# A change to a kernel

A Trainium2 kernel in Tile. Each change is traced through the code before it is run; then its result is given, and at the end why.

## The inputs

From the reference program:

~~~python
D_MODEL = 1024
BATCH = 1
SEQ = 1024
DEPTH = 1
DEC_BATCH = 1
DEC_SEQ = 1024
PAST_LEN = 128
N_META = 16
GRID_W = 64
HEAD_DIM = 64
N_Q_HEADS = 8
N_KV_HEADS = 2
ATTN_WIDTH = N_Q_HEADS * HEAD_DIM
KV_WIDTH = N_KV_HEADS * HEAD_DIM
LRU_WIDTH = D_MODEL - ATTN_WIDTH
LRU_BLOCKS = 8
LRU_BLOCK_W = LRU_WIDTH // LRU_BLOCKS
IN_WIDTH = ATTN_WIDTH + 2 * KV_WIDTH + 2 * LRU_WIDTH
CONV_W = 4
CONV_LEFT = 2
LRU_C = 8.0
ROPE_AXIS_DIM = HEAD_DIM // 2
ROPE_THETA = 10000.0
Q_BLOCK = 128
FFN_HIDDEN = -(-8 * D_MODEL // (3 * 256)) * 256
EPS = 1e-6
kernel_name = "hymba_griffin_axial_gqa_encoder"
_drawn_inputs = setup_inputs
def setup_inputs(seed: int = 0) -> dict:
    key = jax.random.key(seed)
    ks = jax.random.split(key, 24)
    f32 = jnp.float32
    nrm = lambda k, shape, scale: scale * jax.random.normal(k, shape, f32)
    gain = lambda k, shape: 1.0 + 0.02 * jax.random.normal(k, shape, f32)
    u = jax.random.uniform(ks[14], (DEPTH, 2, LRU_WIDTH), f32, minval=0.9, maxval=0.999)
    s = u ** (1.0 / LRU_C)
    lru_lam = jnp.log(s) - jnp.log1p(-s)
    return {
        "x_prompt": jax.random.normal(ks[0], (BATCH, SEQ, D_MODEL), f32),
        "x_sample": jax.random.normal(ks[1], (DEC_BATCH, DEC_SEQ, D_MODEL), f32),
        "meta_tokens": nrm(ks[2], (N_META, D_MODEL), 1.0),
        "norm_mix_g": gain(ks[3], (DEPTH, D_MODEL)),
        "w_in": nrm(ks[4], (DEPTH, D_MODEL, IN_WIDTH), D_MODEL ** -0.5),
        "q_norm_g": gain(ks[5], (DEPTH, HEAD_DIM)),
        "k_norm_g": gain(ks[6], (DEPTH, HEAD_DIM)),
        "conv_w": nrm(ks[7], (DEPTH, CONV_W, LRU_WIDTH), CONV_W ** -0.5),
        "conv_b": nrm(ks[8], (DEPTH, LRU_WIDTH), 0.01),
        "lru_w_a": nrm(ks[9], (DEPTH, 2, LRU_BLOCKS, LRU_BLOCK_W, LRU_BLOCK_W), LRU_BLOCK_W ** -0.5),
        "lru_b_a": nrm(ks[10], (DEPTH, 2, LRU_WIDTH), 0.01),
        "lru_w_x": nrm(ks[11], (DEPTH, 2, LRU_BLOCKS, LRU_BLOCK_W, LRU_BLOCK_W), LRU_BLOCK_W ** -0.5),
        "lru_b_x": nrm(ks[12], (DEPTH, 2, LRU_WIDTH), 0.01),
        "lru_lam": lru_lam,
        "attn_out_g": gain(ks[15], (DEPTH, ATTN_WIDTH)),
        "lru_out_g": gain(ks[16], (DEPTH, LRU_WIDTH)),
        "w_out": nrm(ks[17], (DEPTH, D_MODEL, D_MODEL), D_MODEL ** -0.5),
        "norm_ffn_g": gain(ks[18], (DEPTH, D_MODEL)),
        "w_gate_up": nrm(ks[19], (DEPTH, D_MODEL, 2 * FFN_HIDDEN), D_MODEL ** -0.5),
        "w_down": nrm(ks[20], (DEPTH, FFN_HIDDEN, D_MODEL), FFN_HIDDEN ** -0.5),
        "final_norm_g": gain(ks[21], (D_MODEL,)),
    }
def setup_inputs(seed=0):
    import zlib
    import numpy as np
    out = dict(_drawn_inputs(seed))
    spreads = {}
    factors = {'q_norm_g': 4.66,
     'k_norm_g': 4.675,
     'lru_b_a': 21.95,
     'lru_b_x': 8.0,
     'attn_out_g': 14.993,
     'lru_out_g': 15.025,
     'norm_ffn_g': 5.18,
     'final_norm_g': 7.489}
    for name, (base, spread) in spreads.items():
        noise = np.random.default_rng([zlib.crc32(name.encode()), seed]).standard_normal(out[name].shape)
        drawn = base * np.exp(spread * noise) if base else spread * noise
        out[name] = __import__('jax').numpy.asarray(drawn.astype(out[name].dtype))
    for name, factor in factors.items():
        out[name] = (out[name] * factor).astype(out[name].dtype)
    return out
~~~

## The kernel

This version passes the check below. Parts that the changes do not touch are left out, as marked.

~~~python
from contextlib import ExitStack
import concourse.bass as bass
import concourse.tile as tile
from concourse import mybir
from concourse._compat import with_exitstack
from concourse.masks import make_identity
F32 = mybir.dt.float32
F32R = mybir.dt.float32r
AF = mybir.ActivationFunctionType
ALU = mybir.AluOpType
AX = mybir.AxisListType
PSUM = bass.MemoryType.PSUM
P = 128
D = 1024
KD = D // P
NT = 1024
TT = NT // P
# ... lines 18 to 20 left out
NH = 8
NKV = 2
LW = 512
CT = LW // P
# ... lines 25 to 39 left out
class Engine:
# ... lines 41 to 59 left out
    def __getattr__(self, op):
        fn = getattr(self.eng, op)
        def emit(*args, **kw):
# ... lines 63 to 68 left out
            ins = [a for a in aps if not any(a is o for o in aps[:1])]
# ... lines 70 to 101 left out
class Plan:
# ... lines 103 to 107 left out
        self.tiles = {}
        self.slots = {}
        self.last = {}
        self.bufs = {"rope_sm": 1, "_sm_": 4, "_ps_g_": 5, "_ps_d_": 3}
    @staticmethod
    def key(ap):
        dims = list(ap.ap)
        lo = ap.offset % dims[0][0] if dims[0][0] else ap.offset
        hi = lo + 1
# ... lines 117 to 155 left out
    def done(self, ins, outs, end):
# ... lines 157 to 174 left out
    def spawn(self, g, wait=0.0):
        self.tasks.append([self.now + wait, g])
        return g
# ... lines 178 to 195 left out
    def wait_for(self, cond):
        while not cond():
            self.idle()
# ... lines 199 to 204 left out
def hymba_kernel(ctx, tc, ins, outs, dbg=None):
# ... lines 206 to 210 left out
    spawn, tick, live, wait_for, finish, drain = (
        plan.spawn, plan.tick, plan.live, plan.wait_for, plan.finish, plan.drain)
    sb = ctx.enter_context(tc.tile_pool(name="sb", bufs=1))
    ctx.enter_context(tc.manual_schedule())
    def slot(tag, shape, dt=F32, name=None):
        return sb.tile(shape, dt, tag=tag, name=name or tag)
    def fv(ap):
        return ap.bitcast(F32)
    def dump(name, ap):
        if dbg is not None and name in dbg:
# ... lines 221 to 228 left out
    sm = ctx.enter_context(tc.tile_pool(name="sm", bufs=4))
# ... lines 230 to 240 left out
    g_att = sb.tile([P, CT], F32, name="g_att")
# ... lines 242 to 244 left out
    def bcast_rows(ap, n=P):
        return ap[None, :].to_broadcast([n, ap.shape[0]])
# ... lines 247 to 291 left out
        ab, e, t, t2, acc, mx = (w(i) for i in range(6))
# ... lines 293 to 315 left out
    class WStream:
# ... lines 317 to 333 left out
        def split(self, hi=None, lo=None):
# ... lines 335 to 339 left out
            hi = slot(f"wh{i % 2}", [P, 4, 256], F32R, name="whi") if hi is None else hi
            lo = slot(f"wl{i % 2}", [P, 4, 256], F32R, name="wlo") if lo is None else lo
# ... lines 342 to 364 left out
    def chain(*gs):
        for g in gs:
            yield from g
    S_Q = [f"s{i}" for i in range(4)]
    S_Z = [f"s{i}" for i in range(4, 8)]
    S_K, S_C, S_CH, S_CL, S_XIN, S_GW, S_GR = (f"s{i}" for i in range(10, 17))
    w_in = ins["w_in"][0]
    w_out = ins["w_out"][0]
    def norm_task(src, dst, g_b, n):
        ss = sm.tile([P, 1], F32, tag="ss", name="ss")
        act.activation(dst[:n], src[:n], AF.Square, accum_out=ss[:n])
        yield
        r = rstd(ss[:n], n, D)
        yield
        dve.scalar_tensor_tensor(dst[:n], src[:n], r[:n], g_b[:n], ALU.mult, ALU.mult)
    def trans_half(mk, xn, xs, c0, n, hf):
# ... lines 381 to 384 left out
        hi, lo = xs[hf][:, :, c0:c0 + n], xs[2 + hf][:, :, c0:c0 + n]
# ... lines 386 to 390 left out
        T.x = ins["x"][b]
        kv = [[(slice(0, 256), wcols(w_in, kh, 512, 256))] for kh in range(2)]
        items = []
        for ct in range(CT):
# ... lines 395 to 403 left out
        T.ws = WStream(items, lambda i: pool if i >= (4 if b else 2) else dve, True)
        T.xa, T.xb = (("XH0", "XL0"), ("XH1", "XL1"))[::1 if b == 0 else -1]
        T.xs = [None] * 4
        T.g = sm.tile([P, D], F32, tag="rope", name="gmix", bufs=1)
        T.xt = {}
        T.xn = {}
# ... lines 410 to 414 left out
        T.xt[t] = slot(XT_TAGS[t % 4], [P, D], name="xt")
        sync.dma_start(out=T.xt[t], in_=T.x[t * P:(t + 1) * P, :])
    def xnorm(T, t):
        T.xn[t] = slot(XN_TAGS[t % 4], [P, D], name="xn")
# ... lines 419 to 421 left out
    def xload_all(T, ts):
        for t in ts:
# ... lines 424 to 427 left out
            else:
                T.xn[t] = slot((S_CH, S_CL, "s2", "s3", None, None, S_XIN, S_GW)[t], [P, D], name="xn")
            sync.dma_start(out=T.xn[t], in_=T.x[t * P:(t + 1) * P, :])
    def xnorm_all(T, ts, mk):
        for t in ts:
            ss = sm.tile([P, 2], F32, tag="ssf", name="ssx")
            for hf in range(2):
                act.activation(mk([P, 512], "jk"), T.xn[t][:, hf * 512:hf * 512 + 512], AF.Square,
                               accum_out=ss[:, hf:hf + 1])
            yield
            pool.tensor_tensor(ss[:, 0:1], ss[:, 0:1], ss[:, 1:2], ALU.add)
            r = rstd(ss[:, 0:1], P, D)
# ... lines 440 to 442 left out
            T.xdone.add(t)
    def xtrans_all(T, hf, ts, mk, gap):
        for t in ts:
            while t not in T.xdone:
# ... lines 447 to 449 left out
    def p1(T, b):
        T.st = ExitStack()
        ps = T.ps = T.st.enter_context(tc.tile_pool(name="ps", bufs=1, space=PSUM))
        st = ExitStack()
        ps_a = st.enter_context(tc.tile_pool(name="ps_a", bufs=1, space=PSUM))
        T.tset, T.ti = (0, 1, 2), 0
# ... lines 456 to 466 left out
        T.bank, T.bank_t = bank, bank_t
# ... lines 468 to 470 left out
        ktok = slot(S_K, [P, TT, P], name="ktok")
        vst = slot("V", [P, TT, NKV, P], F32R, name="vst")
        qtok = []
        def norm_rope(ps, dst, C, S, nt, H, tmp, prev, done):
            n = nt * H * HD
            while live(*prev):
                yield
            xnn, sq = tmp(n)
            act.activation(sq.rearrange("p (t d) -> p t d", t=nt), ps, AF.Square)
            yield
            ss = sm.tile([P, nt * H], F32, tag=f"ssh{nt * H}", name="ssh")
            dve.tensor_reduce(ss.rearrange("p (t h) -> p t h", t=nt), sq.rearrange("p (t h d) -> p t h d", t=nt, d=HD),
                              AX.X, ALU.add)
# ... lines 484 to 491 left out
            done.append(1)
            while b == 0 and not T.rope_k:
# ... lines 494 to 510 left out
            dve.tensor_tensor(dst, dst, sq.rearrange("p (t d) -> p t d", t=nt), ALU.add)
            done.append(2)
# ... lines 513 to 522 left out
        def q_rope(qc, t, tmp):
            dst = qtok[t // 2][:, :, qc * 256:qc * 256 + 256]
            yield from norm_rope(dst, dst, ropeC["q"][:, t:t + 2, :], ropeS["q"][:, t:t + 2, :], 2, 4,
                                 tmp, [], r_done[(qc, t)])
        def q_ropes():
            while (0, 0) not in r_done or b == 0 and live(rp):
                yield
            yield from q_rope(0, 0, rope_tmp(lambda: slot(S_GR, [P, D], name="ropet")))
            while live(*lru_tasks):
                yield
            for qc, t in ((1, 0), (0, 2), (1, 2), (0, 4), (1, 4), (0, 6), (1, 6)):
                while (qc, t) not in r_done:
                    yield
                yield from q_rope(qc, t, rope_tmp(lambda: sm.tile([P, D], F32, tag="rope", name="ropet", bufs=1)))
                yield ROPE_GAP
        def kv_post(ps, t, nt, tmp, prev):
# ... lines 539 to 541 left out
            dve.tensor_tensor(vst[:, t:t + nt, :, HD:P], vs, fv(vst[:, t:t + nt, :, 0:HD]), ALU.subtract)
            yield from norm_rope(ps[:, :, 0:128], ktok[:, t:t + nt, :], ropeC["k"][:, t:t + nt, :],
                                 ropeS["k"][:, t:t + nt, :], nt, NKV, tmp, prev,
                                 r_done.setdefault(t, []))
        def kv_meta_post(kp):
# ... lines 547 to 549 left out
            dve.tensor_tensor(vmeta[:, :, HD:P], vs, fv(vmeta[:, :, 0:HD]), ALU.subtract)
            tmp = slot(S_Q[3], [P, 512], name="ropem")[:NM, 0:256]
            act.copy(tmp[:, 128:256], kp[:, 0:128])
            act.activation(tmp[:, 0:128], tmp[:, 128:256], AF.Square)
            yield
            ss = sm.tile([P, NKV], F32, tag="ssh2", name="ssh")
            dve.tensor_reduce(ss[:NM], tmp[:, 0:128].rearrange("p (h d) -> p h d", d=HD), AX.X, ALU.add)
# ... lines 557 to 571 left out
        def q_mm(qc, wbase, order, ready):
            banks = []
            for kh in range(2):
                wh, wl = ws.take(wbase + kh)
                for t in range(TT):
                    i = t // 2
                    if kh == 0 and t % 2 == 0:
                        ready(order[i])
                        banks.append(bank(order[i], [P, 2, 256], "qp"))
                    tok_half(banks[i][:, t % 2, :], NM + t * P, P, wh, wl, kh,
                             kh == 0 and t % 2 == 0, kh == 1 and t % 2 == 1)
                    if t % 2 == 1 and kh == 1:
                        if not qtok:
                            wait_for(lambda: CT - 1 in live_g)
                            qtok.extend(slot(S_Q[i], [P, 2, 512], name=f"qtok{i}") for i in range(4))
                        spawn(q_post(banks[i], t - 1, qc))
# ... lines 588 to 595 left out
        def xin_of(ct):
            if ct == len(xins) and ct < 2:
                xin = slot(("s0", S_XIN)[ct], [P, L + 4], name="xin")
                pool.memset(xin[:, 0:2], 0.0)
                pool.memset(xin[:, L + 2:L + 3], 0.0)
                xins.append(xin)
                css.append(slot(("s1", S_C)[ct], [P, L], name="c"))
            return xins[ct % 2]
        def lru_buffers():
# ... lines 605 to 608 left out
            gwr = B_["gwr"] = slot(S_GR, [P, 4, P], name="gwr")
# ... lines 610 to 612 left out
            B_["gwt"] = slot(S_GW, [P, 2, 4, P], F32R, name="gwt")
            gw_load(0)
        def gw_load(ct):
            for e in range(2):
                for i, nm in enumerate(("lru_w_a", "lru_w_x")):
                    sync.dma_start(
                        out=B_["gwr"][e * 64:(e + 1) * 64, 2 * i:2 * i + 2, e * 64:(e + 1) * 64],
                        in_=ins[nm][0, :, 2 * ct + e].rearrange("d i j -> i d j"))
        def gate_task(ct, d, c0, c1):
# ... lines 622 to 626 left out
            else:
                tr = ltr[cnt[0] % (5 if ct < CT - 1 else 3)]
                cnt[0] += 1
            a, v, w_ = la[:, o:o + n], lv[:, o:o + n], lw[:, o:o + n]
            for i, (dst, hb) in enumerate(((tr, hb_a), (v, hb_x))):
                while next_t() > 0.1:
# ... lines 633 to 640 left out
            dve.scalar_tensor_tensor(v, v, 1.0, css[ct % 2][:, c0:c1], ALU.add, ALU.mult)
# ... lines 642 to 644 left out
            dve.scalar_tensor_tensor(w_, w_, 1.0, tr, ALU.add, ALU.mult)
        def conv_task(ct):
            xin, cs = xins[ct % 2], css[ct % 2]
            dve.tensor_scalar(cs, xin[:, 0:L], convw[:, ct, 0:1], convb[:, ct:ct + 1], ALU.mult, ALU.add)
            dve.scalar_tensor_tensor(cs, xin[:, 1:1 + L], convw[:, ct, 1:2], cs, ALU.mult, ALU.add)
            yield
            dve.scalar_tensor_tensor(cs, xin[:, 2:2 + L], convw[:, ct, 2:3], cs, ALU.mult, ALU.add)
            dve.scalar_tensor_tensor(cs, xin[:, 3:3 + L], convw[:, ct, 3:4], cs, ALU.mult, ALU.add)
# ... lines 653 to 655 left out
        def lru_task(ct):
            while b == 0 and live(lr):
                yield
            live_c[ct] = spawn(conv_task(ct))
            while live(live_c[ct]) or T.n_g < ct:
                yield
            if ct == 0:
                while T.n_mm < 1 or b == 1 and live(T.after):
# ... lines 664 to 670 left out
            dve.tensor_tensor(gwt[:, 1], gwr, fv(gwt[:, 0]), ALU.subtract)
            if ct + 1 < CT:
                gw_load(ct + 1)
            dve.tensor_copy(ch, cs)
            dve.tensor_tensor(cl, cs, fv(ch), ALU.subtract)
            yield
            live_g[ct] = []
            for i, (d, c0, c1) in enumerate([(0, 0, NM), (0, NM, NM + 512), (0, NM + 512, L),
                                             (1, NM + 512, L), (1, NM, NM + 512)]):
                if ct and i == 0:
                    while ct - 1 not in live_f or live(live_f[ct - 1]):
                        yield
                if ct and i == 3:
                    while ct - 1 not in live_r or live(live_r[ct - 1]):
                        yield
                while ct == CT - 1 and i > 3 and live(live_g[ct][i - 3]):
                    yield
                live_g[ct].append(spawn(gate_task(ct, d, c0, c1)))
                if i:
                    yield
            while live(*live_g[ct]):
# ... lines 692 to 697 left out
            while ct == 0 and (T.n_kv == 0 or live(*r0_tasks)):
                yield
            rec = sm.tile([P, NT], F32, tag="rope", name="rec", bufs=1)
            mul = pool if ct < CT - 1 else dve
            def fwd():
                mul.tensor_tensor(lv[:, sf], lv[:, sf], lw[:, sf], ALU.mult)
                yield
                dve.tensor_tensor_scan(lv[:, 0:NM], la[:, 0:NM], lv[:, 0:NM], 0.0, ALU.mult, ALU.add)
                yield
                dve.tensor_tensor_scan(rec, la[:, NM:L], lv[:, NM:L], lv[:, NM - 1:NM], ALU.mult, ALU.add)
            def rev():
                yield
                mul.tensor_tensor(lv[:, sr], lv[:, sr], lw[:, sr], ALU.mult)
                yield
                dve.tensor_tensor_scan(lv[:, sr][:, ::-1], la[:, sr][:, ::-1], lv[:, sr][:, ::-1], 0.0,
                                       ALU.mult, ALU.add)
                yield
                (pool if ct < CT - 1 else dve).tensor_tensor(rec, rec, lv[:, sr], ALU.add)
            live_f[ct] = spawn(fwd())
            live_r[ct] = spawn(rev())
            yield
            while live(live_f[ct], live_r[ct], *live_z[ct]):
# ... lines 720 to 722 left out
        def gelu_task(ct, o, r0):
            t = z[ct][:, r0:r0 + 512]
            act.activation(t, o, AF.Square, scale=GELU_A ** 0.5)
            yield
            dve.scalar_tensor_tensor(t, t, 1.0, o, ALU.add, ALU.mult)
# ... lines 728 to 730 left out
            dve.scalar_tensor_tensor(t, t, 1.0, o, ALU.add, ALU.mult)
# ... lines 732 to 734 left out
        T.n_g = T.n_mm = T.n_kv = 0
        class LruMM:
# ... lines 737 to 757 left out
            def evac(self, ai):
# ... lines 759 to 763 left out
                if lin:
# ... lines 765 to 771 left out
                    if c1 == L:
                        lru_tasks.append(spawn(lru_task(ct)))
                else:
# ... lines 775 to 777 left out
                    live_z.setdefault(ct, []).append(spawn(gelu_task(ct, o, c0 - NM)))
# ... lines 779 to 793 left out
        def xm_task():
            xm = slot(S_C, [P, D], name="xm")
            sync.dma_start(out=xm[:NM], in_=ins["meta_tokens"])
            yield 6.0
            yield from norm_task(xm, xmn, T.g, NM)
# ... lines 799 to 801 left out
        def split_task(bufs):
            for hi, lo in bufs:
                ws.split(hi, lo)
                ws.load()
                yield
        def kv_mm(t, tag, w, tmp):
# ... lines 808 to 812 left out
            r_tasks.append(spawn(kv_post(kp, t, 1, lambda n: (tmp[:, 0], tmp[:, 1]), [])))
        if b == 0:
# ... lines 815 to 817 left out
            xmn = slot(S_GR, [P, D], name="xmn")
            second = (wx[:, 0], wx[:, 1]), (wx[:, 2], wx[:, 3])
            xm = spawn(xm_task(), 9.0)
            early = spawn(split_task(second), 12.0)
            setup = slot(S_Z[3], [P, 1024], name="setup")
            rp, lr = spawn(setup_rope(T, setup)), spawn(setup_lru(setup), 20.0)
            nx = T.nx
            for t in range(TT + 1):
                if t + 2 < TT:
                    nx.append(spawn(xnorm(T, t + 2)))
                if t < TT:
# ... lines 829 to 834 left out
                for hf in range(2):
                    if t < TT:
# ... lines 837 to 840 left out
                if t == 4:
                    finish(early, xm)
# ... lines 843 to 852 left out
            r_tasks.append(spawn(kv_meta_post(mp)))
        else:
            second = [tuple(slot(tag, [P, 4, 256], F32R, name="wkv") for tag in tags)
                      for tags in (("s6", "s7"), ("s3", "s5"))]
            early = spawn(split_task(second))
            mm0 = LruMM(0, first)
        mm0.rest(() if b == 0 else range(NPIN))
        if b == 1:
            finish(early)
            ktmp = sm.tile([P, 4, 2, P], F32, tag="rope", name="kropet", bufs=1)
            for t in range(TT):
# ... lines 864 to 868 left out
        T.n_kv = TT
        for ct in range(1, CT):
            LruMM(ct, (ws.take(2 + 2 * ct, False), ws.take(3 + 2 * ct, False))).rest()
        def z_task():
            while live(T.k_task):
                yield
            zw = T.zw = [slot(t, [P, CT, NT], F32R, name="zw") for t in T.xa]
            zs = T.zs = slot("wl0", [P, NT], name="zs")
            zq = slot("wh0", [P, NT], name="zq")
            for ct in range(CT):
                while live(lru_tasks[ct]):
                    yield
                act.mul(zw[0][:, ct], z[ct], g_lru[:, ct:ct + 1])
                act.activation(zs if ct == 0 else zq, z[ct], AF.Square)
                yield
                dve.scalar_tensor_tensor(zw[1][:, ct], z[ct], g_lru[:, ct:ct + 1], fv(zw[0][:, ct]),
                                         ALU.mult, ALU.subtract)
                if ct:
                    dve.tensor_tensor(zs, zs, zq, ALU.add)
                T.n_z = ct + 1
                yield
        def h_task():
            while live(T.k_task, *lru_tasks):
                yield
            T.h = slot("H", [P, TT, D], name="h")
            for t in range(TT):
                sync.dma_start(out=T.h[:, t, :], in_=T.x[t * P:(t + 1) * P, :])
        def k_prep():
            while T.n_g < CT:
                yield
            T.kh = kh_ = [slot(t, [P, L], F32R, name="kh") for t in (S_C, S_CH)]
            T.kl = kl_ = [slot(t, [P, L], F32R, name="kl") for t in (S_CL, S_GW)]
            tps = []
            for c0 in (0, 512, 1024):
                tp = bank(f"a{c0 // 512}", [P, 512], "ktp")
                tps.append(tp)
# ... lines 905 to 911 left out
            for i, tp in enumerate(tps):
                cc = slice(i * 512, min(i * 512 + 512, L))
                n = cc.stop - cc.start
                for v in range(NKV):
                    same = slice(v * HD, (v + 1) * HD)
                    act.copy(kh_[v][same, cc], tp[same, :n])
                    parts.append((v, same, slice((1 - v) * HD, (2 - v) * HD), cc, tp[same, :n]))
            for v, same, other, cc, src in parts:
                dve.tensor_tensor(kl_[v][same, cc], src, fv(kh_[v][same, cc]), ALU.subtract)
                sync.dma_start(out=fv(kh_[v][other, cc]), in_=fv(kh_[v][same, cc]))
                sync.dma_start(out=fv(kl_[v][other, cc]), in_=fv(kl_[v][same, cc]))
        T.n_z = 0
        T.ropes = spawn(q_ropes())
        def ready(o):
            if o[0] == "t":
                wait_for(lambda: T.n_g == CT)
            if o[0] == "d":
                finish(*live_z[CT - 1][int(o[1]):int(o[1]) + 1])
        for _ in q_mm(0, 10, ("a0", "a1", "d0", "a2"), ready):
            pass
        T.q1 = q_mm(1, 12, ("d1", "t0", "t1", "d0"), ready)
        for kh, t in T.q1:
            if t == 0:
                T.k_task = spawn(k_prep())
                spawn(h_task())
            if t == TT - 1:
                break
        T.z_task = spawn(z_task())
        finish(T.k_task)
        st.close()
        T.r_done = r_done
        T.vst, T.qtok = vst, qtok
    def attention(T, b):
        vst, qtok, kh_, kl_ = T.vst, T.qtok, T.kh, T.kl
        bank, bank_t = T.bank, T.bank_t
        T.tset = (0, 1)
        S = T.st.enter_context(tc.tile_pool(name="ps_s", bufs=1, space=PSUM)).tile([P, 3, 512], F32, name="S")
        dve.memset(S[:, 2, 346:348], NEG)
        n_op = [0]
        def out_block(aw, wt, t, c0, n, r):
            n_op[0] += 1
            op = bank("d0" if T.n_pv == 4 * NH and n_op[0] % 2 else "d1", [P, 512], "op")[:, :n]
            cs_ = slice(c0, c0 + n)
            for ct in range(CT):
                a_h, a_l = aw(ct)
                w_h, w_l = wt(ct)
                mm3(op, a_h, a_l, w_h, w_l, ct == 0, ct == CT - 1)
                if ct < CT - 1 and (n == 512 or ct == 1):
                    yield
            dve.scalar_tensor_tensor(T.h[:, t, cs_], op, r(), T.h[:, t, cs_], ALU.mult, ALU.add)
            yield True
        wl_t = {}
        def wl_raw(ck):
            raw = slot(f"wr{ck % 2}", [P, CT, 256], name="wlraw")
# ... lines 966 to 973 stand in the diff
                pool.tensor_tensor(lo[:, ct], raw[:, ct], fv(hi[:, ct]), ALU.subtract)
            wl_t[ck] = (hi, lo)
        def out_l():
            raws = [wl_raw(0), wl_raw(1)]
            while live(T.z_task):
                yield
            sp = bank("t2", [P, TT, 2], "sp")
            for t in range(TT):
                pe.matmul(sp[:, t, :], lhsT=T.zs[:, t * P:(t + 1) * P], rhs=ones2, start=True, stop=True)
            ssl = sm.tile([P, TT], F32, tag="ssl", name="ssl")
            dve.tensor_copy(ssl, sp[:, :, 0])
            rl = rstd(ssl, P, LW, TT)
            def splits(cks):
                for ck in cks:
                    yield from wl_split(ck, raws.pop(0))
                    if ck < 2:
                        raws.append(wl_raw(ck + 2))
            spawn(splits((0, 1)))
            for ck in range(4):
                while ck not in wl_t:
                    yield
                yield
                hi, lo = wl_t[ck]
                for t in range(TT):
                    yield from out_block(
                        lambda ct: (T.zw[0][:, ct, t * P:(t + 1) * P], T.zw[1][:, ct, t * P:(t + 1) * P]),
                        lambda ct: (hi[:, ct, :], lo[:, ct, :]), t, ck * 256, 256, lambda: rl[:, t:t + 1])
                    T.n_l += 1
                if ck < 2:
                    spawn(splits((ck + 2,)))
                if ck == 2:
                    T.wa_task = spawn(wa_task())
        pt_b = []
# ... lines 1007 to 1013 stand in the diff
            sync.dma_start(out=raw, in_=w_out[pr * 256:pr * 256 + 256, hf * 512:hf * 512 + 512].rearrange(
                "(k p) c -> p k c", p=P))
            return raw
        def wa_task():
            raws = [wa_raw(0), wa_raw(1)]
            for i in range(4):
                hf, pr = divmod(i, 2)
                while T.n_l < (3 * TT + 4, 4 * TT)[hf]:
                    yield
                cs = slice(hf * 512, hf * 512 + 512)
                act.copy(T.zw[0][:, 2 * pr:2 * pr + 2, cs], raws[i])
                yield
                for k, eng in enumerate((dve, pool)):
                    eng.tensor_tensor(T.zw[1][:, 2 * pr + k, cs], raws[i][:, k], fv(T.zw[0][:, 2 * pr + k, cs]), ALU.subtract)
                if i < 2:
                    raws.append(wa_raw(i + 2))
                yield
                T.n_wa = i + 1
        NSUB = 4 * NH * 2
        later = []
        def qs_prep(qb, pr):
            wait_for(lambda: len(T.r_done.get((pr // 2, qb * 2), "")) > 2)
            tp = bank("t2", [P, 256], "qtp")
            for s in range(2):
                pe.transpose(tp[:, s * P:(s + 1) * P], qtok[qb][:, s, pr * P:(pr + 1) * P], idf)
# ... lines 1039 to 1041 left out
            later.append(lambda: dve.tensor_tensor(e[64:128], tp[0:64], fv(e[0:64]), ALU.subtract))
            later.append(lambda: dve.tensor_tensor(o[0:64], tp[64:128], fv(o[64:128]), ALU.subtract))
# ... lines 1044 to 1046 left out
        def scores(j):
            hh, s = (j // 2) % NH, j % 2
# ... lines 1049 to 1053 left out
        def rowmax(j):
            m3 = sm.tile([P, 4], F32, tag="m3", name="m3")
# ... lines 1056 to 1059 left out
        def expo(j):
# ... lines 1061 to 1063 left out
            ssum = sm.tile([P, 1], F32, tag="ssum", name="ssum")
            act.activation(pt.rearrange("p (a b) -> p a b", a=3), S[:, :, :347], AF.Exp, bias=nm, accum_out=ssum)
            p_t[j] = (pt, ssum)
        def normalise(j):
            pt, ssum = p_t[j]
            r = sm.tile([P, 1], F32, tag="rsum", name="rsum")
            dve.reciprocal(r, ssum)
            pool.tensor_tensor(pt[:, :L], pt[:, :L], r.to_broadcast([P, L]), ALU.mult)
        def p_trans(j, part):
# ... lines 1073 to 1080 left out
            hi, lo = pt_b[u][:, 0, ks, cols], pt_b[u][:, 1, ks, cols]
            act.copy(hi, tp)
            later.append(lambda: dve.tensor_tensor(lo, tp, fv(hi), ALU.subtract))
        def p_trans_meta(hd):
# ... lines 1085 to 1089 left out
            later.append(lambda: dve.tensor_tensor(pt_m[:, u, 1, :], tp, fv(pt_m[:, u, 0, :]), ALU.subtract))
        at_t = {}
        def pv(hd):
            qb, hh = hd // NH, hd % NH
            u = hd % 2
            v = hh // 4
            if hh == 0:
                at_t[qb] = slot(("wh0", "s0", "s1", "s2")[qb], [P, CT, 256], name="attnT")
            o = bank("d0", [P, 256], "pvo")
            for k in range(TT):
                for s in range(2):
                    pe.matmul(o, lhsT=vst[:, k, v, :], rhs=pt_b[u][:, s, k, :], start=(k == 0 and s == 0), stop=False)
                if k == 3:
                    yield
            for s in range(2):
                pe.matmul(o, lhsT=vmeta[:, v, :], rhs=pt_m[:, u, s, :], start=False, stop=(s == 1))
            keep = slice((hh % 2) * HD, (hh % 2 + 1) * HD)
            other = slice((1 - hh % 2) * HD, (2 - hh % 2) * HD)
            dst = at_t[qb][keep, hh // 2, :]
            act.copy(dst, o[other])
            dve.tensor_tensor(dst, o[keep], dst, ALU.add)
# ... lines 1111 to 1135 stand in the diff
            def ra(s):
                if not rs:
                    sp = bank("t2", [P, 2, 2], "spa")
                    for i in range(2):
                        pe.matmul(sp[:, i, :], lhsT=at_t[qb][:, 0, i * P:(i + 1) * P], rhs=ones2, start=True, stop=True)
                    ssa = sm.tile([P, 2], F32, tag="ssa", name="ssa")
                    dve.tensor_copy(ssa, sp[:, :, 0])
                    rs.append(rstd(ssa, P, LW, 2))
                return rs[0][:, s:s + 1]
            for hf in range(2):
                while T.n_wa < 2 * hf + 2:
                    yield False
                for s in range(2):
                    yield from out_block(
                        lambda ct: (ah[:, ct, s * P:(s + 1) * P], al[:, ct, s * P:(s + 1) * P]),
                        lambda ct: tuple(w[:, ct, hf * 512:hf * 512 + 512] for w in T.zw),
                        qb * 2 + s, hf * 512, 512, lambda: ra(s))
            T.a_done = qb + 1
        def fill():
            yield from out_l()
            for qb in range(4):
# ... lines 1157 to 1187 stand in the diff
        def flush():
            for f in later:
                f()
            later.clear()
        flush()
        for j in range(-1, NSUB + 2):
            if 0 <= j < NSUB:
                normalise(j)
            if j + 1 < NSUB:
                scores(j + 1)
                rowmax(j + 1)
            flush()
            tick(TK)
            if j == 1:
                assert next(T.q1, None) is None
                pt_b.extend(slot(t, [P, 2, TT, 256], F32R, name="pt") for t in T.xb)
            if 0 <= j - 1 < NSUB:
                p_trans(j - 1, 0)
                flush()
            if j + 1 < NSUB:
# ... lines 1208 to 1213 left out
                for _ in range(4):
                    next(T.q1)
            elif not next(filler, None):
                next(filler, None)
            if 0 <= j - 1 < NSUB:
                p_trans(j - 1, 1)
                if j % 2 == 0:
                    p_trans_meta((j - 1) // 2)
            if (j + 3) % 4 == 0 and 4 <= j + 3 < NSUB:
                qs_prep((j + 3) // 16, ((j + 3) // 4) % 4)
            T.n_sub = j + 2
            tick(TK)
# ... lines 1226 to 1241 stand in the diff
    def ffn(T, b, nxt):
        h = T.h
        out = outs[b]
        st = ExitStack()
        ps_g = st.enter_context(tc.tile_pool(name="ps_g", bufs=5, space=PSUM))
        ps_d = st.enter_context(tc.tile_pool(name="ps_d", bufs=3, space=PSUM))
        ws = T.ws2
        x2a = [slot(t, [P, 4, NT], F32R, name="x2" + t) for t in T.xa]
# ... lines 1250 to 1260 stand in the diff
            raw = slot((S_CH, S_CL)[t % 2], [P, D], name="wdraw")
            sync.dma_start(out=raw, in_=ins["w_down"][0, t * P:(t + 1) * P, :])
            if t % 3 == 1:
                both = slot("V", [P, 2, D], F32R, name="wdv")
                hi, lo = both[:, 0], both[:, 1]
            else:
                a_, b_ = ("s6", "s7") if t % 3 == 0 else (S_K, S_C)
                hi = slot(a_, [P, D], F32R, name="wdh")
                lo = slot(b_, [P, D], F32R, name="wdl")
            act.copy(hi, raw)
            pool.tensor_tensor(lo, raw, fv(hi), ALU.subtract)
            wd_t[t] = (hi, lo)
        def gu(t, side=None, begin=lambda kh: None):
            accs = [ps_g.tile([P, 512], F32, tag="g", name="gu") for _ in range(4)]
            ah = slot(f"s{2 * (t % 3)}", [P, NT], F32R, name="acth")
            al = slot(f"s{2 * (t % 3) + 1}", [P, NT], F32R, name="actl")
            for kh in range(2):
                wh, wl = ws.take(2 * t + kh)
                begin(kh)
                for i in range(4):
                    w0 = (i % 2) * P
                    c0 = (i // 2) * 512
                    while side and not done[kh] >= set(range(c0 // P, c0 // P + 4)):
                        next(side)
                    for k in range(4):
# ... lines 1286 to 1288 left out
                        if side and k % 2:
                            next(side, None)
                    if kh == 1 and i % 2 == 1:
                        g, u = accs[i - 1], accs[i]
                        sg = slot(S_XIN if i == 1 else S_GW, [P, 2, 512], name="silu")
                        act.activation(sg[:, 0], g, AF.Tanh, scale=0.5)
                        dve.scalar_tensor_tensor(sg[:, 1], sg[:, 0], 1.0, g, ALU.add, ALU.mult)
                        dve.scalar_tensor_tensor(sg[:, 0], sg[:, 1], 0.5, u, ALU.mult, ALU.mult)
                        act.copy(ah[:, c0:c0 + 512], sg[:, 0])
                        dve.tensor_tensor(al[:, c0:c0 + 512], sg[:, 0], fv(ah[:, c0:c0 + 512]), ALU.subtract)
            act_t[t] = (ah, al)
        def down(ts, tmps=None):
            for t in range(TT):
                for hf in range(2):
                    op = ps_d.tile([P, 512], F32, tag="d", name="dn")
                    cs_ = slice(hf * 512, hf * 512 + 512)
                    for i, ht in enumerate(ts):
                        ah, al = act_t[ht]
                        wh, wl = wd_t[ht]
                        mm3(op, ah[:, t * P:(t + 1) * P], al[:, t * P:(t + 1) * P], wh[:, cs_], wl[:, cs_],
                            i == 0, i == len(ts) - 1)
                    if tmps is None or hf == 0:
                        dve.tensor_tensor(h[:, t, cs_], op, h[:, t, cs_], ALU.add)
                    else:
                        tmp = tmps[:, t % 2]
                        act.copy(tmp, op)
                        pool.tensor_tensor(h[:, t, cs_], tmp, h[:, t, cs_], ALU.add)
                    yield t, hf
        def final(t, junk):
            ss = sm.tile([P, 2], F32, tag="ssf", name="ssf")
            for hf in range(2):
                jk = mk_g([P, 512], "jk") if junk is None else junk[:, hf * 512:hf * 512 + 512]
                act.activation(jk, h[:, t, hf * 512:hf * 512 + 512], AF.Square, accum_out=ss[:, hf:hf + 1])
            yield
            pool.tensor_tensor(ss[:, 0:1], ss[:, 0:1], ss[:, 1:2], ALU.add)
            r = rstd(ss[:, 0:1], P, D)
            yield
# ... lines 1326 to 1332 stand in the diff
        wd_load(0)
        wd_load(1)
        gu(1)
        gf_b = slot(S_GR, [P, D], name="gfin")
        sync.dma_start(out=gf_b, in_=bcast_rows(ins["final_norm_g"]))
        if nxt is None:
            groups = [[t, t + 1] for t in range(0, NHT - 4, 2)] + [[NHT - 4], [NHT - 3, NHT - 2, NHT - 1]]
        else:
            groups = [[t, t + 1] for t in range(0, NHT, 2)]
        mk_d = lambda sh, nm: ps_d.tile(sh, F32, tag="d", name=nm)
        mk_g = lambda sh, nm: ps_g.tile(sh, F32, tag="g", name=nm)
        nxt_gu = 2
        def begin(kh):
            if kh == 0:
# ... lines 1347 to 1350 left out
                nxt.xdone = set()
                nxt.nx = [spawn(xnorm_all(nxt, ts, mk_d), w) for ts, w in (((0, 3, 5), 3.5), ((2, 4, 1), 5.0))]
            else:
                nxt.ws.split()
                xs_alloc(nxt, 0)
                nxt.tr = spawn(xtrans_all(nxt, 0, (0, 2, 3, 4, 5, 1), mk_d, 0.8))
        for i, g in enumerate(groups):
            while nxt_gu <= min(NHT - 1, g[-1] + 1):
                wd_load(nxt_gu)
                if nxt is not None and nxt_gu == NHT - 1:
                    p1_begin(nxt, b + 1)
                    sync.dma_start(out=nxt.g, in_=bcast_rows(ins["norm_mix_g"][0]))
# ... lines 1363 to 1370 left out
        if nxt is not None:
# ... lines 1372 to 1376 left out
            def rest():
                spawn(xnorm_all(nxt, (6, 7), mk_g), 3.0)
                while live(nxt.tr):
                    yield
                yield from xtrans_all(nxt, 1, (0, 2, 3, 4, 5, 1), mk_g, 0.8)
                for hf in range(2):
                    yield from xtrans_all(nxt, hf, (6, 7), mk_g, 0.8)
            rest_t = spawn(rest())
# ... lines 1385 to 1387 left out
            junk = slot("s2", [P, D], name="junk")
            def finals():
                for t in range(TT):
                    yield from final(t, junk)
            nxt.after = spawn(finals(), 1.0)
        else:
            for t, hf in down(groups[-1]):
                tick()
                if hf == 1:
                    spawn(final(t, None))
            drain()
        st.close()
    def ffn_stream(T):
        wgu = ins["w_gate_up"][0]
        items = []
        for t in range(NHT):
            for kh in range(2):
                items.append([
# ... lines 1406 to 1408 left out
        T.ws2 = WStream(items, lambda i: pool if i % 2 else dve)
# ... lines 1410 to 1413 left out
    for T in trunks:
        T.ffn_begin = lambda T=T: ffn_stream(T)
    T = trunks[0]
    p1_begin(T, 0)
    xload(T, 0)
    sync.dma_start(out=T.g, in_=bcast_rows(ins["norm_mix_g"][0]))
# ... lines 1420 to 1424 left out
    T.nx = []
    for t in range(2):
        T.nx.append(spawn(xnorm(T, t)))
# ... lines 1428 to 1434 left out
_INS = ['meta_tokens', 'norm_mix_g', 'w_in', 'q_norm_g', 'k_norm_g', 'conv_w', 'conv_b',
        'lru_w_a', 'lru_b_a', 'lru_w_x', 'lru_b_x', 'lru_lam', 'attn_out_g', 'lru_out_g', 'w_out',
        'norm_ffn_g', 'w_gate_up', 'w_down', 'final_norm_g']
# ... lines 1438 to 1446 left out
def build(inputs, dbg_shapes=None):
# ... lines 1448 to 1450 left out
    arrays, ins = {}, {}
# ... lines 1452 to 1456 left out
    ins["x"] = [a[0] for a in xs]
    for n in _INS:
        ins[n] = put("in_" + n, inputs[n])
    ins["rope"] = put("in_rope", rope_tables())
    outs = [nc.dram_tensor(f"out_{i}", (1, NT, D), F32, kind="ExternalOutput").ap()[0] for i in range(2)]
    dbg = {n: nc.dram_tensor(n, s, F32, kind="ExternalOutput").ap() for n, s in (dbg_shapes or {}).items()}
    with tile.TileContext(nc) as tc:
        hymba_kernel(tc, ins, outs, dbg)
    return nc, arrays
def kernel(**inputs):
    from concourse.bass_utils import run_bass_kernel_spmd
    nc, arrays = build(inputs)
    r = run_bass_kernel_spmd(nc, [arrays], core_ids=[0])
    return tuple(r.results[0][f"out_{i}"] for i in range(2))
~~~

## The check

Each version is built for the chip and then run in the instruction-level simulator with its race detector on. The run must end, and the outputs must be finite and agree with the reference within bounds. A version can fail by a data race, a semaphore race, a deadlock, NaN or inf, wrong values, a read of memory that it has not written, or a refusal by the build. The simulator fills memory that was never written with NaN and refuses most reads of bytes that still belong to an earlier tile. Tile gives a tile its slot at its first write; tiles of one tag take their slots in the order in which the code first writes them, while other ready work may be reordered; a deadlock over slots is found when the kernel is built.

## Change 1, to the kernel above

~~~diff
--- before.py
+++ after.py
@@ -966,8 +966,8 @@
             sync.dma_start(out=raw, in_=w_out[LW:, ck * 256:(ck + 1) * 256].rearrange("(k p) c -> p k c", p=P))
             return raw
         def wl_split(ck, raw):
-            hi = slot(("wh1", "s7")[ck % 2], [P, CT, 256], F32R, name="wLh")
-            lo = slot(("wl1", "wl0")[ck % 2], [P, CT, 256], F32R, name="wLl")
+            hi = slot(("s7", "wh1")[ck % 2], [P, CT, 256], F32R, name="wLh")
+            lo = slot(("wl0", "wl1")[ck % 2], [P, CT, 256], F32R, name="wLl")
             act.copy(hi, raw)
             for ct in range(CT):
                 yield
@@ -1007,7 +1007,7 @@
         p_tags = [S_GR, "s4", "s5", "s6"]
         pt_m = slot(S_K, [NM, 2, 2, 256], F32R, name="ptm")
         qs_t = slot(S_XIN, [P, 2, 2, 256], F32R, name="qs")
-        T.n_l = T.n_wa = T.n_prep = T.n_pv = T.a_done = T.n_x2 = T.n_sub = 0
+        T.n_l = T.n_wa = T.n_prep = T.n_pv = T.a_done = T.n_sub = 0
         def wa_raw(i):
             hf, pr = divmod(i, 2)
             raw = slot(f"wr{pr}", [P, 2, 512], name="woraw")
@@ -1111,25 +1111,24 @@
             T.n_pv = hd + 1
             yield
         a_t = {}
-        def a_prep():
-            for qb in range(4):
-                for ct in range(CT):
-                    while T.n_pv < qb * NH + 2 * ct + 2 or T.a_done < qb or T.n_l < 3 * TT:
-                        yield
-                    at = at_t[qb]
-                    if ct == 0:
-                        a_t[qb] = tuple(slot(t, [P, CT, 256], F32R, name=t + "a") for t in ("wh1", "wl1"))
-                    ah, al = a_t[qb]
-                    act.mul(ah[:, ct], at[:, ct], g_att[:, ct:ct + 1])
+        def a_prep(qb):
+            while T.n_l < (3 + qb % 2) * TT or T.a_done < qb - 1 or T.n_pv < qb * NH + 2:
+                yield
+            at = at_t[qb]
+            ah, al = a_t[qb] = tuple(slot(t, [P, CT, 256], F32R, name=t + "a")
+                                     for t in (("s7", "wl0"), ("wh1", "wl1"))[qb % 2])
+            for ct in range(CT):
+                while T.n_pv < qb * NH + 2 * ct + 2:
                     yield
-                    dve.scalar_tensor_tensor(al[:, ct], at[:, ct], g_att[:, ct:ct + 1], fv(ah[:, ct]), ALU.mult, ALU.subtract)
-                    yield
-                    act.activation(at[:, ct], at[:, ct], AF.Square)
-                    yield
-                    if ct:
-                        pool.tensor_tensor(at[:, 0], at[:, 0], at[:, ct], ALU.add)
-                        yield
-                    T.n_prep += 1
+                act.mul(ah[:, ct], at[:, ct], g_att[:, ct:ct + 1])
+                yield
+                dve.scalar_tensor_tensor(al[:, ct], at[:, ct], g_att[:, ct:ct + 1], fv(ah[:, ct]), ALU.mult, ALU.subtract)
+                yield
+                act.activation(at[:, ct], at[:, ct], AF.Square)
+                yield
+                if ct:
+                    pool.tensor_tensor(at[:, 0], at[:, 0], at[:, ct], ALU.add)
+                T.n_prep += 1
         def out_a(qb):
             ah, al = a_t[qb]
             rs = []
@@ -1157,31 +1156,35 @@
                 while T.n_prep < (qb + 1) * CT:
                     yield False
                 yield from out_a(qb)
-        x2 = T.x2 = []
-        X2S = ["s7", "s0", "s3", "s1", S_C, S_GR, S_XIN, S_GW]
-        X2_FREE = [lambda: T.a_done > 0, lambda: T.a_done > 1, lambda: T.a_done > 1 and T.n_sub > 60,
-                   lambda: T.a_done > 2] + [lambda: T.a_done > 2 and T.n_sub >= NSUB] * 2 + \
-                  [lambda: T.a_done > 3] * 2
-        def x2norm():
+        x2 = T.x2 = {}
+        X2S = ["s0", "s3", "s1", S_C, S_GR, S_XIN, S_GW, "s4"]
+        X2_SUB = [0, 60, 0, NSUB, NSUB + 3, NSUB, NSUB, NSUB + 3]
+        T.x2_done = set()
+        def x2norm(t, g2):
+            while T.a_done < max(2, t // 2 + 1) or T.n_sub < X2_SUB[t] or not g2:
+                yield
+            x2[t] = slot(X2S[t], [P, D], name="x2n")
+            yield from norm_task(T.h[:, t, :], x2[t], g2[0], P)
+            yield
+            T.x2_done.add(t)
+        def x2norms():
+            g2 = []
+            for t in range(TT):
+                spawn(x2norm(t, g2))
             while T.a_done < 1 or live(T.ropes):
                 yield
-            g2 = sm.tile([P, D], F32, tag="rope", name="gffn", bufs=1)
-            sync.dma_start(out=g2, in_=bcast_rows(ins["norm_ffn_g"][0]))
+            g = sm.tile([P, D], F32, tag="rope", name="gffn", bufs=1)
+            sync.dma_start(out=g, in_=bcast_rows(ins["norm_ffn_g"][0]))
             yield 4.0
-            for t in range(TT):
-                while not X2_FREE[t]():
-                    yield
-                x2.append(slot(X2S[t], [P, D], name="x2n"))
-                yield from norm_task(T.h[:, t, :], x2[t], g2, P)
-                T.n_x2 = t + 1
-                yield
+            g2.append(g)
         def ffn_start():
             while T.a_done < 3:
                 yield
             T.ffn_begin()
         ffn_t = spawn(ffn_start())
-        spawn(x2norm())
-        spawn(a_prep())
+        spawn(x2norms())
+        for qb in range(4):
+            spawn(a_prep(qb))
         filler = fill()
         pvs = iter(())
         qs_prep(0, 0)
@@ -1226,16 +1229,14 @@
         for _ in pvs:
             pass
         xs = T.x2s = [slot(t, [P, 4, NT], F32R, name="x2" + t) for t in T.xb]
-        early = []
+        T.x2_in = [set(), set()]
         for step in filler:
             if step is False:
                 plan.idle()
             tick()
-            while len(early) < T.n_x2:
-                t = len(early)
+            for t in sorted(T.x2_done - T.x2_in[0]):
                 trans_half(bank_t, x2[t], [xs[0], None, xs[1]], t * P, P, 0)
-                early.append(t)
-        T.n_early = len(early)
+                T.x2_in[0].add(t)
         finish(ffn_t)
         dump(f"h1{b}", T.h)
         T.st.close()
@@ -1250,11 +1251,13 @@
         xs = [T.x2s[0], x2a[0], T.x2s[1], x2a[1]]
         def x2t(hf, ts):
             for t in ts:
-                wait_for(lambda: T.n_x2 > t)
+                if t in done[hf]:
+                    continue
+                wait_for(lambda: t in T.x2_done)
                 trans_half(lambda sh, nm: ps_d.tile(sh, F32, tag="d", name=nm), T.x2[t], xs, t * P, P, hf)
                 done[hf].add(t)
                 yield
-        done = [set(range(T.n_early)), set()]
+        done = T.x2_in
         act_t = {}
         wd_t = {}
         def wd_load(t):
@@ -1326,7 +1329,7 @@
             dve.scalar_tensor_tensor(h[:, t, :], h[:, t, :], r, gf_b, ALU.mult, ALU.mult)
             sync.dma_start(out=out[t * P:(t + 1) * P, :], in_=h[:, t, :])
             yield
-        side = chain(x2t(0, range(T.n_early, 4)), x2t(1, range(4)), x2t(0, range(max(4, T.n_early), 8)), x2t(1, range(4, 8)))
+        side = chain(x2t(0, range(4)), x2t(1, range(4)), x2t(0, range(4, 8)), x2t(1, range(4, 8)))
         gu(0, side)
         for _ in side:
             pass
~~~

### Trace

1. Hunks in order.
 - `wl_split`: even ck moves to tags s7/wl0, odd ck to wh1/wl1.
 - The counter line loses `T.n_x2`.
 - `a_prep` becomes four tasks `a_prep(qb)`, with `a_t` in s7/wl0 for even qb and wh1/wl1 for odd qb. They share `T.n_prep`.
 - `x2norm` becomes eight tasks. `X2S` is now s0, s3, s1, S_C, S_GR, S_XIN, S_GW, s4, gated by `T.a_done`, `X2_SUB` and `g2`.
 - The tail loop and `x2t` track `T.x2_done` and `T.x2_in`; `done` aliases `T.x2_in`; the `side` ranges change.

2. `wl_split`. Tag wl0 held `T.zs`, read by `pe.matmul(sp[:, t, :], lhsT=T.zs...` in `out_l`, and that is emitted before `spawn(splits((0, 1)))`. Tag s7 held z[3], last read in `z_task`, and `while live(T.z_task)` precedes the splits. Tags wh1/wl1 carried the second half of the q weights, but `out_l` starts only once `T.q1` is used up. Chunk ck+2 is spawned after the eight blocks of ck are emitted. Closed.

3. `a_prep` slots. qb=0 waits `T.n_l >= 24`: chunks 0 to 2 are emitted, and chunk 2 was the last user of s7/wl0. qb=1 waits 32, so chunk 3 on wh1/wl1 is finished. qb=2 needs `a_done >= 1`, so out_a(0) has left s7/wl0. qb=3 needs `a_done >= 2`, so out_a(1) has left wh1/wl1. Closed.

4. Can the shared `n_prep` reach 4(qb+1) while a_prep(qb) is unfinished? If tasks 0 and 1 started together, two increments each would open out_a(0) too early. The filler emits about one 256-wide block per subtile (`yield` gives None, then `yield True`), so n_l=24 and n_l=32 lie about eight subtiles apart. Task 0 needs some 13 resumes and n_pv=8. Task 2 needs n_pv 24 for its last ct, while task 3 starts at 26. The spacing makes overlap unlikely, though no line enforces it; the tick code is left out. Possible, not shown.

5. `at_t` tags are `("wh0", "s0", "s1", "s2")[qb]`. Writers and readers for qb=2 (s1): `pv` for heads 16 to 23 writes it, a_prep(2) reads it and overwrites it with squares, and out_a(2) reads `lhsT=at_t[qb][:, 0, ...]` in `ra(s)`. That last read is emitted only at the end of the first out_block of out_a(2). The tile is dead no earlier than within out_a(2), before `T.a_done` becomes 3.

6. `x2norm` gates, t by t, are `T.a_done < max(2, t // 2 + 1) or T.n_sub < X2_SUB[t]`.
 - t=0, s0: at_t[1], dead at a_done=2; gate 2. Closed.
 - t=1, s3: qtok[3]. The last `qs_prep(3, 3)` falls at j+3=60, so j=57, after which n_sub is 59. Gate 60. Closed.
 - t=2, s1: max(2, 2)=2 and X2_SUB[2]=0. The gate opens at a_done=2, but by step 5 s1 still belongs to at_t[2], which out_a(2) has yet to read.
 - t=3, S_C (kh): n_sub=64 at j=62, after scores(63). Closed.
 - t=4, S_GR and t=7, s4 (p_tags): 67 is reached at j=65, after the last p_trans at j=64. Closed.
 - t=5, S_XIN (qs_t) and t=6, S_GW (kl): 64 again, after the last scores. Closed.

7. Does something else delay x2norm(2) past out_a(2)? The remaining gate is `not g2`. `x2norms` fills it after a_done=1, with T.ropes finished and a wait of 4.0. out_a(1) alone has four 512-wide blocks, about two subtiles each, after a_done=1. The ropes for qb=3 must be complete by `qs_prep(3, 0)`, at j=45. So g2 is filled near or before a_done=2. The removed table gave tag s1 the test `T.a_done > 2`, a stricter gate than the new one.

8. When is a_done=2? `out_l` takes about 32 subtiles from around j=1 or a little later, then out_a(0) and out_a(1) about 8 each: near j=53. At that point n_pv is about 25, so at_t[2] has long been written by pv(16) onward. The main loop still has subtiles to emit. The next ticks resume x2norm(2), which emits `act.activation(dst[:n], src[:n], AF.Square, ...)` with dst in s1, while the first `ra` of out_a(2) lies about two subtiles ahead.

9. What does that write do? A tile receives its slot at its first write, and the release of at_t[2] depends on all of its accessors, the later `pe.matmul` in `ra` included. So ACT's Square into x2[2] waits for a PE matmul emitted afterwards. The kernel uses `tc.manual_schedule()`, taken here as keeping the emitted order. The Trainium skill (PSUM page) states that the ScalarE queue is strict FIFO, so every later ACT instruction stands behind the Square.

10. Does PE need those later ACT instructions before the `ra` matmul? Between the two, the loop emits scores(j+1), whose PSUM tile S is a single one read by `act.activation(pt..., S[:, :, :347], AF.Exp...)`, and p_trans, whose `act.copy(hi, tp)` empties the transpose banks before reuse. The Trainium skill (TensorE page) has MATMULs starting and completing in program order, so the `ra` matmul cannot pass those scores and transposes. PE waits for ACT's exp and copies, ACT waits for the slot, and the slot waits for PE: a cycle.

11. The rest. In gu(0), `sg = slot(S_XIN ...)` is written at kh=1, i=1, while x2[5] sits in S_XIN. Before it, `done[1]` must hold tiles 0 to 3, and the `next(side, None)` calls of kh=0 at k=1 and 3 for i=2 and 3 have given four steps, covering hf 1 of tiles 4 to 7. `ah`/`al` of gu(0) in s0/s1 follow both halves of x2[0] and x2[2]. `x2t` skips finished tiles, and `done = T.x2_in` is filled by both loops. `g2[0]` is the loaded row tile, in an SBUF operand DVE already took. Closed.

12. Weighing: the shared counter of step 4 is only possible. The s1 gate of steps 6 to 10 is wrong on the estimated schedule by a wide margin: x2[2] asks for a slot whose owner is read only in later code. The slot wait closes a cycle through ACT and PE, expected to be found at build time. A stale read of at_t[2] would be the alternative only if the slot were handed over early, against the release rule.

Verdict before the run: it deadlocks (chance of passing: 5 in 100).

### Result

The version deadlocked.

~~~text
DeadlockException: Deadlock detected!
Tile wraw_16790 (needed by I-16791, InstDMACopy from kernel.py::77) is waiting for a slot of tag 'wr0' of pool 'sb' (bufs=1); all of that tag's slots are held by wraw_16619.
Tile x2n_16213 (needed by I-16215, InstActivation from kernel.py::100) is waiting for a slot of tag 's1' of pool 'sb' (bufs=1); all of that tag's slots are held by attnT_14903.
Tile spa_16289 (needed by I-16290, InstMatmult from kernel.py::100) is waiting for a slot of tag 't2' of pool 'ps' (bufs=1); all of that tag's slots are held by qtp_16228.
If the tiles on a line above must be live at the same time, raise bufs= for their tag or give some of them another tag.
  line 1471, in kernel: nc, arrays = build(inputs)
  line 1466, in build: with tile.TileContext(nc) as tc:
~~~

## Why change 1 failed

Another version passed the same check. Against the failing version:

~~~diff
--- before.py
+++ after.py
@@ -1157,11 +1157,12 @@
                     yield False
                 yield from out_a(qb)
         x2 = T.x2 = {}
-        X2S = ["s0", "s3", "s1", S_C, S_GR, S_XIN, S_GW, "s4"]
-        X2_SUB = [0, 60, 0, NSUB, NSUB + 3, NSUB, NSUB, NSUB + 3]
+        X2S = ["s0", "s3", S_C, "s1", S_GR, S_XIN, S_GW, "s4"]
+        X2_SUB = [0, 60, NSUB, 0, NSUB + 3, NSUB, NSUB, NSUB + 3]
+        X2_OUT = [2, 2, 2, 3, 3, 3, 4, 4]
         T.x2_done = set()
         def x2norm(t, g2):
-            while T.a_done < max(2, t // 2 + 1) or T.n_sub < X2_SUB[t] or not g2:
+            while T.a_done < X2_OUT[t] or T.n_sub < X2_SUB[t] or not g2:
                 yield
             x2[t] = slot(X2S[t], [P, D], name="x2n")
             yield from norm_task(T.h[:, t, :], x2[t], g2[0], P)
~~~

The message names x2n_16213 waiting for tag 's1', held by attnT_14903. `at_t[qb]` takes `("wh0", "s0", "s1", "s2")[qb]`, so the holder is `at_t[2]`. The changed `X2S` gives s1 to t=2, whose gate is `max(2, t // 2 + 1)` = 2 with `X2_SUB[2]` = 0.

`T.a_done` becomes 2 at the end of out_a(1). `at_t[2]` is still read in out_a(2) by `pe.matmul(sp[:, i, :], lhsT=at_t[qb][:, 0, ...` inside `ra`. The Square of `norm_task`, I-16215, is therefore emitted before the matmul I-16290 that reads `at_t[2]`. The deciding rule comes from the message: a tile waits while its tag's one slot is held.

I-16290 itself waits for bank t2, held by qtp_16228, a `qs_prep` transpose emitted after the Square. Its evacuation is likely an ACT copy queued behind the Square; those lines are left out. That closes the cycle. The wr0 line is likely a later consequence.

The repair gives t=2 S_C with `NSUB` and gives s1 to t=3 with `X2_OUT[3]` = 3, past out_a(2). It cures the fault. The removed table guarded s1 with `T.a_done > 2`.

On a chip. The build stops while the instructions are being ordered, so no program exists and nothing reaches a chip.

The trace in hindsight. Steps 5 to 8 decided it: the s1 gate at 2 against a last read in out_a(2). The message confirms tag, holder and waiter. Step 10 had the cycle's shape; the message shows the transpose bank t2 as the contested one, while its scores branch is not named.

Step 6 says of t=2 "the gate opens at a_done=2", which is right, and its other gates fit the repair. Step 7 is wrong on one point: `qs_prep(3, 0)` at j=45 waits only for `r_done` of (0, 6), while the last rope, (1, 6), is first awaited by `qs_prep(3, 2)` at j=53. Its conclusion stands, since the message shows that the Square was emitted before the matmul in `ra`. Step 8's "near j=53" is an estimate resting on the left-out tick code. Step 9 assumed the effect of `tc.manual_schedule()`. Step 10 rested on the printed `act.copy(hi, tp)` of `p_trans`; it did not name the `qs_prep` transposes, whose evacuation is partly left out.

Step 4's shared `T.n_prep` is also in the passing version, which passed; one run does not exclude it on another pacing.

To carry over. When a change reorders a list of slot tags, check each tag's new gate against the last emitted read of that tag's earlier tile, here a read inside the consumer that raises the counter only at its end.
